# A change to a kernel

A Trainium2 kernel in Tile. Each change is traced through the code before it is run; then its result is given, and at the end why.

## The inputs

From the reference program:

~~~python
D_MODEL = 2048
BATCH = 1
SEQ = 256
DEPTH = 2
D_ATTN = D_MODEL
D_SSM = D_MODEL
D_MIX = D_ATTN + D_SSM
HEAD_DIM = 128
N_HEADS_ATTN = D_ATTN // HEAD_DIM
N_KV_GROUPS = 2
HEADS_PER_GROUP = N_HEADS_ATTN // N_KV_GROUPS
KV_WIDTH = N_KV_GROUPS * HEAD_DIM
CMP_BLOCK = 32
CMP_STRIDE = 16
CMP_RATIO = CMP_BLOCK // CMP_STRIDE
CMP_HIDDEN = 256
SLC_BLOCK = 64
N_SELECT = 16
WINDOW = 512
Q_BLOCK = 128
ROPE_THETA = 10000.0
NEG_INF = -1e30
SEL_FORCED = 1e4
SSM_HEAD_DIM = 64
N_HEADS_SSM = D_SSM // SSM_HEAD_DIM
N_SSM_GROUPS = 8
SSM_HEADS_PER_GROUP = N_HEADS_SSM // N_SSM_GROUPS
D_STATE = 128
CONV_WIDTH = 4
CONV_DIM = D_SSM + 2 * N_SSM_GROUPS * D_STATE
SSD_CHUNK = 256
PROJ_WIDTHS = (D_ATTN, KV_WIDTH, KV_WIDTH, KV_WIDTH, KV_WIDTH, KV_WIDTH, KV_WIDTH,
               3 * N_HEADS_ATTN, D_ATTN, CONV_DIM, N_HEADS_SSM, D_SSM)
D_PROJ = sum(PROJ_WIDTHS)
POS_OFFSET_MAX = 4096
kernel_name = "hymba_nsa_mamba2_hybrid"
_first_inputs = setup_inputs
~~~

## The kernel

This version passes the check below. Parts that the changes do not touch are left out, as marked.

~~~python
from contextlib import ExitStack
import numpy as np
import concourse.bacc as bacc
import concourse.bass as bass
import concourse.tile as tile
from concourse import mybir
from concourse._compat import with_exitstack
from concourse.bass_utils import run_bass_kernel_spmd
F32 = mybir.dt.float32
F32R = mybir.dt.float32r
I32 = mybir.dt.int32
AF = mybir.ActivationFunctionType
OP = mybir.AluOpType
SEQ, DM, DEPTH = 256, 2048, 2
NK = DM // 128
EPS = 1e-6
NEG = -1e30
O_Q, O_KC, O_VC, O_KS, O_VS, O_KW, O_VW = 0, 2048, 2304, 2560, 2816, 3072, 3328
O_GATE, O_ZA, O_X, O_B, O_C, O_DT, O_ZS = 3584, 3632, 5680, 7728, 8752, 9776, 9808
P_NW, P_CW, P_CB, P_DS, P_NA, P_NS = 0, 16, 144, 176, 192, 208
P_PE, P_DTB, P_AL, P_FN, NP_ = 224, 288, 320, 352, 368
C_ID, C_MK, C_M2, C_CM, C_RV, C_I4, C_IF, C_SG, NC_ = 0, 128, 512, 768, 800, 801, 833, 834, 835
NF = 4
WARM = (1, 2, 1, 1, 1, 1, 1, 0)
WAITS = [1, 0, 0, 4, 0, 2, 0, 0, 0, 2, 0, 2, 0, 0, 0, 1, 1, 2, 0, 0, 0, 1, 1, 0, 3, 3, 2, 2, 0, 2, 1, 1, 2, 1, 0, 1, 1, 1, 1, 4, 3, 1, 1, 3, 4, 0, 1, 0, 0, 4, 4, 2, 2, 0, 1, 2, 0, 2, 2, 0, 1, 1, 1, 3]
EN = 3
ROPE, SINW = 37, 2
W1S, W1N, W1B = 8, 2, 4
def coltiles():
    t = [("gd", 0)]
    for g in range(8):
        t += [("C", g), ("B", g), ("x", 2 * g), ("x", 2 * g + 1), ("z", 2 * g), ("z", 2 * g + 1)]
    t += [("kc", 0), ("kc", 1), ("vc", 0), ("vc", 1)]
    t += [("q", 0), ("q", 1), ("ks", 0), ("kw", 0), ("ks", 1), ("kw", 1)]
    t += [("vs", 0), ("vw", 0), ("vs", 1), ("vw", 1)]
    for p in range(8):
        if p < 7:
            t += [("q", 2 * p + 2), ("q", 2 * p + 3)]
        t += [("za", 2 * p), ("za", 2 * p + 1)]
    return t
COL0 = {"C": O_C, "B": O_B, "x": O_X, "z": O_ZS, "kc": O_KC, "vc": O_VC, "ks": O_KS,
        "kw": O_KW, "vs": O_VS, "vw": O_VW, "q": O_Q, "za": O_ZA}
def items():
    out = []
    n = 0
    s = None
    tiles = coltiles()
    out += [("p",) + t + (hf,) for hf in range(2) for t in tiles[:NF]]
    for kind, i in tiles[NF:]:
        for hf in range(2):
            out.append(("p", kind, i, hf))
            if kind == "kc" and s is None:
                s = 0
            if s is not None:
                s += 1
                while n < 32 and s >= W1S and n < (s - W1S + W1N) // W1N * W1B:
                    out.append(("w", n // 16, n % 16))
                    n += 1
    tail = out[-4:]
    del out[-4:]
    for half in range(2):
        for d in range(NK):
            out += [("o", d, 2 - 2 * half, half), ("o", d, 3 - 2 * half, half)]
            if half == 0 and d == 1:
                out += tail
    return out
ITEMS = items()
WITEMS = [it for it in ITEMS if it[0] != "w"]
NS = len(WITEMS)
NW1 = 32
@with_exitstack
def body(ctx: ExitStack, tc: tile.TileContext, wst, w1, xin, pos, w2, par, con, y):
    nc = tc.nc
    ACT, DVE, PE, POOL = nc.scalar, nc.vector, nc.tensor, nc.gpsimd
    RS, RA = 5, 1
    FIRST = ((0, 256), (256, 512), (512, 1024))
    NR, NH, NL, LH, LL = 5, 4, 4, 2, 2
    pp = ctx.enter_context(tc.tile_pool(name="pp", bufs=1))
    qq = ctx.enter_context(tc.tile_pool(name="qq", bufs=1, space=bass.MemoryType.PSUM))
    dd = ctx.enter_context(tc.tile_pool(name="dd", bufs=1, space=bass.MemoryType.DRAM))
    ctx.enter_context(tc.manual_schedule())
    cnt = [0]
    def sb(shape, tag, dt=F32, bufs=1):
        cnt[0] += 1
        return pp.tile(shape, dt, tag=tag, name=f"{tag}_{cnt[0]}", bufs=bufs)
    def pst(tag, shape=(128, 512), bufs=1):
        cnt[0] += 1
        return qq.tile(list(shape), F32, tag=tag, name=f"p{tag}_{cnt[0]}", bufs=bufs)
    def W(k):
        for _ in range(WAITS[k]):
            yield
    table = [None]
    def act(out, in_, f=AF.Copy, **kw):
        if f in (AF.Ln, AF.Exp) and table[0] != AF.Exp:
            ACT.preload_act_table_set("natural_log_exp_and_others")
            table[0] = AF.Exp
        elif f in (AF.Silu, AF.Sin):
            table[0] = f
        ACT.activation(out, in_, f, **kw)
    def tt(out, a, b, op):
        DVE.tensor_tensor(out, a, b, op=op)
    def stt(out, a, s, b, op0, op1):
        DVE.scalar_tensor_tensor(out, a, s, b, op0=op0, op1=op1)
    def f(ap):
        return ap.bitcast(F32)
    def lo(out, full, hi):
        tt(out, full, f(hi), OP.subtract)
    def mm(out, lhsT, rhs, start, stop):
        PE.matmul(out, lhsT, rhs, start=start, stop=stop, skip_group_check=True)
    def mm3(out, ah, al, bh, bl, start, stop):
        mm(out, ah, bh, start, False)
        mm(out, ah, bl, False, False)
        mm(out, al, bh, False, stop)
    raw, hi_t, lo_t = {}, {}, {}
    state = {"dma": 0, "hi": 0, "lo": 0}
    def pump_dma():
        while state["dma"] < min(state["lo"] + NR, DEPTH * NS):
            d = state["dma"]
            raw[d] = sb([128, 1024], "wr", bufs=NR)
            nc.sync.dma_start(raw[d], wst[d])
            state["dma"] += 1
    def split(i, part=1024):
        while state["hi"] < min(i + LH + 1, DEPTH * NS):
            j = state["hi"]
            state["hi"] += 1
            hi_t[j] = sb([128, 1024], "wh", F32R, bufs=NH)
            for c in range(0, 1024, part):
                act(hi_t[j][:, c:c + part], raw[j][:, c:c + part])
        while state["lo"] < min(i + LL + 1, DEPTH * NS):
            j = state["lo"]
            state["lo"] += 1
            lo_t[j] = sb([128, 1024], "wl", F32R, bufs=NL)
            for c in range(0, 1024, part):
                lo(lo_t[j][:, c:c + part], raw[j][:, c:c + part], hi_t[j][:, c:c + part])
            pump_dma()
    xw = sb([128, NK + NK * SEQ], "xT")
    nw0 = xw[:, 0:NK]
    xT = xw[:, NK:].rearrange("p (a b) -> p a b", a=NK)
    cst = sb([128, NC_], "con")
    prm = sb([128, NP_], "par")
    attn = sb([128, NK, SEQ], "att")
    reg = attn.rearrange("p a b -> p (a b)")
    posi = sb([128, SEQ], "sin").bitcast(I32)
    def pump_one():
        d = state["dma"]
        raw[d] = sb([128, 1024], "wr", bufs=NR)
        nc.sync.dma_start(raw[d], wst[d])
        state["dma"] += 1
    def load_x(a, b):
        c = NK + SEQ * a if a else 0
        nc.sync.dma_start(xw[:, c:NK + SEQ * b], xin[:, c:NK + SEQ * b])
    raw[0] = sb([128, 1024], "wr", bufs=NR)
    state["dma"] = 1
    for a, b in FIRST:
        nc.scalar.dma_start(raw[0][:, a:b], wst[0][:, a:b])
    load_x(0, 1)
    load_x(1, 4)
# ... lines 158 to 163 left out
    pump_one()
    nc.sync.dma_start(prm, par[0])
    nc.sync.dma_start(cst, con)
    pump_dma()
    ident = cst[:, C_ID:C_ID + 128]
    mk3 = cst[:, C_MK:C_MK + 384]
    ones = cst[:, C_MK + 128:C_MK + 256]
# ... lines 171 to 175 left out
    eps = sb([128, 1], "eps")
# ... lines 177 to 179 left out
    sq = [None]
    cosT = sb([128, SEQ], "cos")
    sinT = [None]
    def rope_tables():
        for _ in range(ROPE):
# ... lines 185 to 192 left out
        MG = 12582912.0
# ... lines 194 to 205 left out
        src = ang
# ... lines 207 to 210 left out
        PI = float(np.nextafter(np.float32(np.pi), np.float32(0)))
        DVE.tensor_scalar(r, r, PI, -PI, op0=OP.min, op1=OP.max)
        for _ in range(SINW):
            yield
        act(sn, r, AF.Sin)
        act(ang, r, AF.Sin, scale=0.5)
        yield
        tt(ang, ang, ang, OP.mult)
        yield
        DVE.tensor_scalar(cosT, ang, -2.0, 1.0, op0=OP.mult, op1=OP.add)
        yield
        DVE.tensor_scalar(sn, sn, cst[:, C_SG:C_SG + 1], None, op0=OP.mult)
    one = sb([128, 1], "one", F32R)
    onr = one.to_broadcast([128, 128])
    KT = [sb([128, 2, 2, 272], f"KT{g}", F32R) for g in range(2)]
    VC = [sb([96, 2, 128], f"VC{g}", F32R) for g in range(2)]
    PC = [None]
    for t in KT:
        POOL.memset(f(t[:, :, 0, 256:272]), 0.0)
    hd = sb([128, 2, 128], "hd")
    POOL.memset(hd, 0.0)
    hg = hd.rearrange("p b (g n) -> p b g n", g=2)
    cs = sb([128, 2, 32], "cs")
    dts = sb([128, 2, 32], "dts")
    gates = sb([128, 2, 48], "gates")
    def rms(srcs, n, v, y0, end=False, on=None, w=None):
        ps = pst("t", bufs=2)
        for j, a in enumerate(srcs):
            mm(ps[:, :256], ones if on is None else on, a, j == 0, j == len(srcs) - 1)
        yield from W(w[0]) if w else (None,)
        act(y0, ps[:, :256], AF.Ln, scale=1.0 / n, bias=eps)
        act(y0, y0, AF.Exp, scale=-0.5)
        if end:
            DVE.tensor_scalar(v, ps[:, :256], 1.0 / n, EPS, op0=OP.mult, op1=OP.add)
        else:
            act(v, ps[:, :256], AF.Identity, scale=1.0 / n, bias=eps)
        yield from W(w[1]) if w else (None,)
        stt(v, v, -0.5, y0, OP.mult, OP.mult)
        tt(v, v, y0, OP.mult)
        stt(v, v, 1.5, y0, OP.add, OP.mult)
    def sumsq(x_ap, first):
        if first:
            sq[0] = sb([128, 256], "SQ")
            act(sq[0], x_ap, AF.Square)
        else:
            t = sb([128, 256], "ev")
            act(t, x_ap, AF.Square)
            POOL.tensor_tensor(sq[0], sq[0], t, op=OP.add)
    sides = []
    pending = []
    def tick():
        for s in list(sides):
            try:
                next(s)
            except StopIteration:
                sides.remove(s)
    def after(fn):
        pending.append(fn)
    rr = [None]
    def rmul(dst):
        POOL.tensor_tensor(dst, dst, rr[0], op=OP.mult)
    def evac(ps, dst, mul=True):
        t = sb([128, 256], "ev")
        act(t, ps[:, 256:512])
        tt(dst, ps[:, :256], t, OP.add)
        if mul:
            rmul(dst)
    def scaled(src, wcol, dst):
        act(dst[:, :256], src, scale=wcol)
        stt(dst[:, 256:], src, wcol, f(dst[:, :256]), OP.mult, OP.subtract)
    def rope(u, c, s):
        n = u.shape[-1]
        t = sb([128, 256], "rt")
        t = t[:, :n] if len(u.shape) == 2 else t[:, :u.shape[1] * n].rearrange("p (a b) -> p a b", b=n)
        tt(t[0:64], u[64:128], s[64:128], OP.mult)
        tt(t[64:128], u[0:64], s[0:64], OP.mult)
        tt(u, u, c, OP.mult)
        tt(u, u, t, OP.add)
    wz = sb([128, 512], "za", F32R)
    DVE.memset(f(wz), 0.0)
    pz = pst("b2", (128, 1024))[:, 0:512]
    for _ in range(6):
        mm(pz, wz[:, 0:128], wz, True, True)
    h = [None] * NK
    def make_h(a, b):
        for k in range(a, b):
            h[k] = sb([128, 512], f"h{k}", F32R)
            scaled(xT[:, k], nw0[:, k:k + 1], h[k])
    state["hi"] = state["lo"] = 1
    hi_t[0] = sb([128, 1024], "wh", F32R, bufs=NH)
    lo_t[0] = sb([128, 1024], "wl", F32R, bufs=NL)
    for j, (a, b) in enumerate(FIRST):
        make_h((0, 1, 2)[j], (1, 2, 4)[j])
        act(hi_t[0][:, a:b], raw[0][:, a:b])
        lo(lo_t[0][:, a:b], raw[0][:, a:b], hi_t[0][:, a:b])
    make_h(4, 8)
    split(1 - LH)
    nc.gpsimd.dma_start(posi, bass.AP(tensor=pos.tensor, offset=pos.offset, ap=[[0, 128], [1, SEQ]]))
    xf = xT.rearrange("p a b -> p (a b)")
    def square(c):
        act(reg[:, c:c + 1024], xf[:, c:c + 1024], AF.Square)
    def first_slots(slot):
        if slot < 2:
            make_h(8 + 4 * slot, 12 + 4 * slot)
            square(1024 * slot)
        elif slot == 2:
            square(2048)
            tt(reg[:, 0:1024], reg[:, 0:1024], reg[:, 1024:2048], OP.add)
        elif slot == 3:
            square(3072)
            tt(reg[:, 0:1024], reg[:, 0:1024], reg[:, 2048:3072], OP.add)
        elif slot == 4:
            tt(reg[:, 0:1024], reg[:, 0:1024], reg[:, 3072:4096], OP.add)
            tt(reg[:, 0:512], reg[:, 0:512], reg[:, 512:1024], OP.add)
    sqs = [reg[:, 0:256], reg[:, 256:512]]
    for L in range(DEPTH):
        hn, sn = "hs"[L % 2], "sh"[L % 2]
        nxt = [None] * NK
        ms = [None] * NK
        V = [[None] * 2 for _ in range(2)]
        C = {}
        w1t = []
        def pump_w1(n):
            while len(w1t) < min(n, NW1):
                t = sb([128, 2, 256], "V", bufs=4)
                nc.sync.dma_start(t, w1[L * NW1 + len(w1t)])
                w1t.append(t)
        def gd_side(G):
            while not rr:
                yield
            rmul(G)
# ... lines 342 to 344 left out
            if L == 0:
                sides.append(rope_tables())
            yield from W(28)
            ps = pst("t", bufs=2).rearrange("p (a b) -> p a b", a=4)
            for b in range(2):
                PE.transpose(ps[:, b, :], G[:, b * 128:b * 128 + 128], ident)
            yield from W(29)
            x, e, z, q = (reg[:, 3584 + 64 * j:3648 + 64 * j].rearrange("p (a b) -> p a b", a=2) for j in range(4))
# ... lines 353 to 379 left out
            cT = sb([128, 256], "rt")[0:32]
            act(cT, ps[0:32, :256])
            cum = C["cum"] = dd.tile([32, 256], F32, tag="cum", name=f"cum_{L}", bufs=2)
# ... lines 383 to 395 left out
            DVE.tensor_scalar(gv[:, 0, :, 0], gv[:, 0, :, 0], rv, None, op0=OP.mult)
        def conv_side(U, dst, ct):
            while not rr:
                yield
# ... lines 400 to 410 left out
        def spread_side(g):
            while "cum" not in C:
                yield
            E = C["E", g] = sb([128, 1536], "B", bufs=2).rearrange("p (h l) -> p h l", h=4)
            cum = C["cum"]
            for to, a, b in ((0, 0, 256), (256, 128, 256)):
                src = bass.AP(tensor=cum.tensor, offset=cum.offset + 1024 * g + a,
                              ap=[[0, 128], [256, 4], [1, b - a]])
                nc.sync.dma_start(E[:, :, to:to + b - a], src)
        def ssm_side(g, CV):
# ... lines 421 to 442 left out
            E = C["E", g]
# ... lines 444 to 508 left out
        def build_U(u, g, kv):
            U = C["U", kv]
            pe = prm[:, P_PE + 32 * kv:P_PE + 32 * kv + 32]
            yield from W(43)
            DVE.tensor_copy(U[:, 16:32, g, 15], pe[:, 16:32])
            v = u.rearrange("p (c i) -> p i c", i=16)
            for r in range(2):
                n = 16 - r
                tt(U[:, r * 16:r * 16 + 16, g, 0:n], v[:, :, r:16],
                   pe[:, r * 16:r * 16 + 16, None].to_broadcast([128, 16, n]), OP.add)
        def cmp_side(kv, acc):
            s = sb([128, 256], "uu", bufs=3)
# ... lines 521 to 560 left out
        def k_side(u, g, b):
            yield from W(53)
            rope(u, cosT, sinT[0])
            yield from W(54)
            u = u.rearrange("p (a b) -> p a b", a=2)
            c = slice(128 * b, 128 * b + 128)
            act(KT[g][:, 0, :, c], u)
            yield from W(55)
            lo(KT[g][:, 1, :, c], u, KT[g][:, 0, :, c])
            C["nk"] = C.get("nk", 0) + 1
# ... lines 571 to 583 left out
        def q_side(u, i):
            yield from W(60)
            while C["py"] < 7:
                yield
            Q = C["Q", i] = sb([128, 2, 256], "Q", F32R, bufs=2)
            rope(u, cosT, sinT[0])
            yield from W(61)
            act(Q[:, 0], u)
            yield from W(62)
            lo(Q[:, 1], u, Q[:, 0])
            if i % 2:
                sides.append(att_side(i // 2, (C["Q", i - 1], Q)))
        SC = -float(128 ** -0.5)
        def att_side(p, Q):
# ... lines 598 to 601 left out
            A = sb([128, 1600], "A")
            S = A[:, 64:1600].rearrange("p (h c) -> p h c", h=2)
# ... lines 604 to 606 left out
            def scores(hh):
                s0 = pst("b1")
                for i, (a, b) in enumerate(((0, 0), (0, 1), (1, 0))):
                    mm(s0[:, :272], Q[hh][:, a, 0:128], kt[:, b, 0, :], i == 0, i == 2)
                s1 = pst("b2", (128, 1024))
                for i, (a, b) in enumerate(((0, 0), (0, 1), (1, 0))):
                    mm(s1[:, 0:272], Q[hh][:, a, 128:256], kt[:, b, 0, :], i == 0, i == 2)
                    mm(s1[:, 512:768], Q[hh][:, a, 128:256], kt[:, b, 1, 0:256], i == 0, i == 2)
                return s0, s1.rearrange("p (a b) -> p a b", a=2)
            def views(hh):
                s = S[:, hh]
                return [s[:, 0:128], s[:, 128:256], Sc[:, hh, 0],
                        s[:, 256:512].rearrange("p (a b) -> p a b", a=2),
                        s[:, 512:768].rearrange("p (a b) -> p a b", a=2), Sc[:, hh, 1]]
            def ttr(o, i, m, acc):
                DVE.tensor_tensor_reduce(out=o, in0=i, in1=m, op0=OP.add, op1=OP.min, scale=SC,
                                         scalar=3e38, accum_out=acc)
            def masked(hh, s0, s1):
                v = views(hh)
                ins = [(s0[:, 0:128], m2[:, 1]), (s0[:, 128:256], m2[:, 1]), (s0[:, 256:272], cm[:, 0]),
                       (s1[:, :, 0:128], m2), (s1[:, :, 128:256], m2), (s1[:, 0, 256:272], cm[:, 1])]
                for j, (i, m) in enumerate(ins):
                    ttr(v[j], i, m, nm[:, hh, j // 3, j % 3:j % 3 + 1])
            def expo(hh):
                v = views(hh)
                for j in range(6):
                    act(v[j], v[j], AF.Exp, scale=-1.0, bias=nm[:, hh, j // 3, j % 3:j % 3 + 1],
                        accum_out=sm[:, hh, j // 3, j % 3:j % 3 + 1])
# ... lines 635 to 662 left out
            PH = sb([128, 1536], "B", F32R, bufs=2)
            PL = sb([128, 1536], "B", F32R, bufs=2)
# ... lines 665 to 723 left out
                sq[0] = sb([128, 256], "SQ")
# ... lines 725 to 730 left out
                r = sb([128, 256], "uu", bufs=3)
                yield from rms([sq[0]], DM, r, sb([128, 256], "uu", bufs=3))
# ... lines 733 to 743 left out
                    C["prm"] = sb([128, NP_], "par")
                    nc.gpsimd.dma_start(C["prm"], par[L + 1])
        ma = [None] * NK
        def on_coltile(kind, i, ps):
            if kind == "gd":
                G = sb([128, 512], "za")[:, 0:256]
                evac(ps, G, False)
                sides.append(gd_side(G))
            elif kind in ("C", "B", "x"):
                g = i // 2 if kind == "x" else i
                if kind == "x":
                    assert C.get("cv", -1) >= g - 2
                if kind == "C":
                    if g % 2:
                        t = reg[:, 0:1536]
                    else:
                        if g == 0:
                            C["A"] = sb([128, 1600], "A")
                        t = C["A"][:, 0:1536]
                    C["CV"] = t.rearrange("p (a b) -> p a b", a=6)
                U = sb([128, 256], "uu", bufs=3)
                evac(ps, U, False)
                ct = {"C": 24 + i, "B": 16 + i, "x": i}[kind]
                s = {"C": 0, "B": 1, "x": 2 + i % 2}[kind]
                sides.append(conv_side(U, C["CV"][:, s], ct))
            elif kind == "z":
                evac(ps, C["CV"][:, 4 + i % 2])
                if i % 2:
                    sides.append(ssm_side(i // 2, C["CV"]))
                else:
                    sides.append(spread_side(i // 2))
            elif kind in ("kc", "vc"):
                if i == 0 and kind == "kc":
                    C["w2"] = sb([128, 4, 128], "za")
                    nc.gpsimd.dma_start(C["w2"], w2[L])
                    pump_w1(4)
                    for j, X in ((1, sb([128, 1600], "A")), (0, sb([128, 1536], "B", bufs=2))):
                        C["U", j] = X[:, 0:1024].rearrange("p (r g n) -> p r g n", r=32, g=2)
                u = sb([128, 256], "uu", bufs=3)
                evac(ps, u)
                sides.append(build_U(u, i, int(kind == "vc")))
            elif kind in ("ks", "kw", "vs", "vw"):
                u = sb([128, 256], "uu", bufs=3)
                evac(ps, u)
                sides.append((k_side if kind[0] == "k" else v_side)(u, i, int(kind[1] == "w")))
            elif kind == "q":
                if i == 0:
                    PC[0] = sb([96, 256], "PC", F32R)
                u = sb([128, 256], "uu", bufs=3)
                evac(ps, u)
                sides.append(q_side(u, i))
            elif kind == "za":
                if i % 2 == 0:
                    C["za", i // 2] = sb([128, 512], "za")
                z = C["za", i // 2]
                evac(ps, z[:, 256 * (i % 2):256 * (i % 2) + 256])
                if i % 2:
                    def zs(z=z, p=i // 2):
                        yield from W(63)
                        act(z, z, AF.Silu)
                        C["zs", p] = 1
                    sides.append(zs())
        slot = -1
        acc_of = {}
        for it in ITEMS:
            if it[0] == "w":
                kv, j = it[1], it[2]
                if j == 0:
                    C["acc"] = pst("b2", (128, 1024)) if kv == 0 else pst("o")
                acc = C["acc"]
                U = C["U", kv].rearrange("p r g n -> p r (g n)")
                rw = w1t[16 * kv + j]
                for m in range(2):
                    q = 2 * (j % 2) + m
                    mm(acc[32 * q:32 * q + 32, 0:256], U[:, 2 * j + m], rw[:, m], j < 2, j > 13)
                pump_w1(16 * kv + j + 5)
                if j == 15:
                    sides.append(cmp_side(kv, acc))
                    if kv:
                        C["w1v"] = 1
                continue
            slot += 1
            i = L * NS + slot
            if it[0] == "p":
                first, last = it[3] == 0, it[3] == 1
                src = h[8 * it[3]:8 * it[3] + 8]
            else:
                d, kq = it[1:3]
                first, last = kq % 2 == 0, kq % 2 == 1
                src = ms[8 * kq - 16:8 * kq - 8] if kq >= 2 else ma[8 * kq:8 * kq + 8]
            if first:
                acc_of[it[1:3] if it[0] == "p" else d] = (
                    pst("o") if slot == 1 else pst("b1") if slot == 3 else pst("pj", bufs=2))
            ps = acc_of[it[1:3] if it[0] == "p" else d]
            wh = hi_t[i].rearrange("p (k c) -> p k c", k=8)
            wl = lo_t[i].rearrange("p (k c) -> p k c", k=8)
            final = i == DEPTH * NS - 1
            n = 8 if final else 2 if it[0] == "p" and (L or slot) else 1
            for a in range(0, 8, n):
                for k in range(a, a + n):
                    mm(ps, wh[:, k], src[k], first and k == 0, False)
                for k in range(a, a + n):
                    mm(ps[:, 0:256], wl[:, k], src[k][:, 0:256], False, last and k == 7)
                if L == 0 and slot == 0:
                    for _ in range(WARM[a]):
                        mm(pz, wz[:, 0:128], wz, True, True)
            if slot == 3:
                for fn in pending:
                    fn()
                pending[:] = []
            split(i)
            if slot == 0:
                rr[:] = []
                rt_ = sb([128, 256], "rr")
                rgen = rms(sqs, DM, rt_, sb([128, 256], "uu", bufs=3))
            if L == 0:
                first_slots(slot)
            if slot == (0 if L else RS):
                next(rgen)
            if slot == (1 if L else RS + RA):
                next(rgen)
            if slot == (1 if L else RS + RA + 1):
                for _ in rgen:
                    pass
                rr.append(rt_)
            todo, pending[:] = list(pending), []
            for fn in todo:
                fn()
            tick()
            if last:
                if it[0] == "p":
                    after(lambda kind=it[1], j=it[2], ps=ps: on_coltile(kind, j, ps))
                else:
                    def fin(d=it[1], half=it[3], ps=ps):
                        tt(xT[:, d], xT[:, d], ps[:, 256:512], OP.add)
                        tt(xT[:, d], xT[:, d], ps[:, 0:256], OP.add)
                        if not half:
                            return
                        if d < NK - 1:
                            sumsq(xT[:, d], d == 0)
                        else:
                            t = sb([128, 256], "ev")
                            act(t, xT[:, d], AF.Square)
                            C["sqs"] = [sq[0], t]
                        if L + 1 < DEPTH:
                            nxt[d] = sb([128, 512], f"{sn}{d}", F32R)
                            scaled(xT[:, d], C["prm"][:, P_NW + d:P_NW + d + 1], nxt[d])
                        else:
                            act(xT[:, d], xT[:, d], scale=prm[:, P_FN + d:P_FN + d + 1])
                    after(fin)
        for fn in pending:
            fn()
        pending[:] = []
        while sides:
            tick()
        h, sqs = nxt, C["sqs"]
        if L + 1 < DEPTH:
            prm = C["prm"]
    r = sb([128, 256], "rr")
    for _ in rms(sqs, DM, r, sb([128, 256], "uu", bufs=3), True):
        pass
    for c, n in ((0, 1), (1, 1), (2, 2), (4, 2), (6, 2), (8, 2), (10, 2), (12, 2), (14, 2)):
        eng = POOL if c in (4, 10) else DVE
        x2 = xT[:, c:c + n]
        eng.tensor_tensor(x2, x2, r[:, None, :].to_broadcast([128, n, 256]), op=OP.mult)
        nc.sync.dma_start(y[:, c:c + n], x2)
def constants():
    c = np.zeros((128, NC_), np.float32)
    i = np.arange(128)
    tri = (i[:, None] <= i[None, :]).astype(np.float32)
    c[:, C_ID:C_ID + 128] = np.eye(128)
    c[:, C_MK:C_MK + 128] = tri
    c[:, C_MK + 128:C_MK + 256] = 1.0
    c[:, C_MK + 256:C_MK + 384] = tri
    c[:, C_M2 + 128:C_M2 + 256] = np.where(i[None, :] <= i[:, None], 0.0, NEG)
    for b in range(2):
        t = i + 128 * b
        n = np.arange(16)
        ok = (16 * n[None, :] + 31 <= t[:, None]) & (n[None, :] < 15)
        c[:, C_CM + 16 * b:C_CM + 16 * b + 16] = np.where(ok, 0.0, NEG)
    c[:, C_RV] = i >= 31
    for r in range(128):
        c[r, C_I4 + r % 32] = 1.0
    c[:, C_IF] = np.tile((10000.0 ** (-np.arange(64, dtype=np.float64) / 64)).astype(np.float32), 2)
    c[:, C_SG] = np.where(i < 64, 1.0, -1.0)
    return c
def pack_weights(w_in, w_out):
    out = np.empty((DEPTH * NS, 128, 1024), np.float32)
    for l in range(DEPTH):
        wi = w_in[l].reshape(2, 8, 128, -1)
        wo = w_out[l].reshape(4, 8, 128, -1)
        for n, it in enumerate(WITEMS):
            d3 = out[l * NS + n].reshape(128, 8, 128)
            if it[0] == "p":
                kind, i, hf = it[1:]
                if kind == "gd":
                    d3[:] = 0.0
                    d3[:, :, 0:48] = wi[hf][:, :, O_GATE:O_GATE + 48].transpose(1, 0, 2)
                    d3[:, :, 64:96] = wi[hf][:, :, O_DT:O_DT + 32].transpose(1, 0, 2)
                else:
                    c = COL0[kind] + 128 * i
                    d3[:] = wi[hf][:, :, c:c + 128].transpose(1, 0, 2)
            else:
                d, kq = it[1], it[2]
                d3[:] = wo[kq][:, :, 128 * d:128 * d + 128].transpose(1, 0, 2)
    return out
def pack_w1(w1k, w1v):
    w = np.stack([w1k, w1v], 1).reshape(DEPTH * NW1, 2, 128, 256)
    return np.ascontiguousarray(w.transpose(0, 2, 1, 3))
def cols(v):
    return v.reshape(-1, 128).T
def pack_params(norm_w, pe_k, pe_v, conv_w, conv_b, dt_bias, a_log, d_skip,
                norm_attn_w, norm_ssm_w, final_norm_w):
    p = np.zeros((DEPTH, 128, NP_), np.float32)
    for l in range(DEPTH):
        q = p[l]
        q[:, P_NW:P_NW + 16] = cols(norm_w[l])
        q[:, P_CW:P_CW + 128] = conv_w[l].reshape(4, 32, 128).transpose(2, 1, 0).reshape(128, 128)
        q[:, P_CB:P_CB + 32] = cols(conv_b[l])
        q[:, P_DS:P_DS + 16] = cols(np.repeat(d_skip[l], 64))
        q[:, P_NA:P_NA + 16] = cols(norm_attn_w[l])
        q[:, P_NS:P_NS + 16] = cols(norm_ssm_w[l])
        q[:, P_PE:P_PE + 32] = pe_k[l].T
        q[:, P_PE + 32:P_PE + 64] = pe_v[l].T
        q[:, P_DTB:P_DTB + 32] = dt_bias[l][None, :]
        q[:, P_AL:P_AL + 32] = a_log[l][None, :]
        q[:, P_FN:P_FN + 16] = cols(final_norm_w)
    return p
def layout(x, positions, norm_w, w_in, cmp_pe_k, cmp_w1_k, cmp_w2_k, cmp_pe_v, cmp_w1_v, cmp_w2_v,
           conv_w, conv_b, dt_bias, a_log, d_skip, norm_attn_w, norm_ssm_w, w_out, final_norm_w):
    A = lambda v: np.asarray(v)
    return [
        pack_weights(A(w_in), A(w_out)),
        pack_w1(A(cmp_w1_k), A(cmp_w1_v)),
        np.ascontiguousarray(np.concatenate([
            cols(A(norm_w)[0]), A(x)[0].T.reshape(NK, 128, SEQ).transpose(1, 0, 2).reshape(128, NK * SEQ)], 1)),
        np.ascontiguousarray(A(positions)[0]),
        np.ascontiguousarray(np.stack([A(cmp_w2_k), A(cmp_w2_v)], 1).reshape(DEPTH, 4, 128, 128).transpose(0, 2, 1, 3)),
        pack_params(A(norm_w), A(cmp_pe_k), A(cmp_pe_v), A(conv_w), A(conv_b),
                    A(dt_bias), A(a_log), A(d_skip), A(norm_attn_w), A(norm_ssm_w), A(final_norm_w)),
        constants(),
    ]
_NAMES = ("wst", "w1", "xin", "pos", "w2", "par", "con")
def kernel(**inputs):
    arrays = layout(**inputs)
    nc = bacc.Bacc("TRN2", target_bir_lowering=False, num_devices=1)
    aps = [nc.dram_tensor(n, a.shape, mybir.dt.from_np(a.dtype), kind="ExternalInput").ap()
           for n, a in zip(_NAMES, arrays)]
    y = nc.dram_tensor("y", (128, NK, SEQ), F32, kind="ExternalOutput").ap()
    with tile.TileContext(nc) as tc:
        body(tc, *aps, y)
    if not nc.is_finalized():
        nc.finalize()
    r = run_bass_kernel_spmd(nc, [dict(zip(_NAMES, arrays))], core_ids=[0])
    out = np.asarray(r.results[0]["y"])
    return np.ascontiguousarray(out.transpose(2, 1, 0).reshape(1, SEQ, DM))
~~~

## The check

Each version is built for the chip and then run in the instruction-level simulator with its race detector on. The run must end, and the outputs must be finite and agree with the reference within bounds. A version can fail by a data race, a semaphore race, a deadlock, NaN or inf, wrong values, a read of memory that it has not written, or a refusal by the build. The simulator fills memory that was never written with NaN and refuses most reads of bytes that still belong to an earlier tile. Tile gives a tile its slot at its first write; tiles of one tag take their slots in the order in which the code first writes them, while other ready work may be reordered; a deadlock over slots is found when the kernel is built. The race detector takes semaphore waits and drains, with what follows from them, as order. Queue order serves between TensorE's matmuls and transposes, except in the row-tile case below; on another engine it does not order a compute instruction's write after an earlier compute instruction's read, whatever the distance. It also counts as data races, when nothing orders them, two engines on one PSUM bank and 32-partition quadrant, reads included; two matmuls from different row tiles of one tiling mode into one bank and quadrant; and two Pool instructions in which different Q7 cores both read or both write the same 16 partitions, the cores being counted from each operand's start partition. A wait on an engine's compute instruction covers its earlier compute instructions. Most reads of SBUF or PSUM bytes last written under another tensor's name are refused, padding included.

## Change 1, to the kernel above

~~~diff
--- before.py
+++ after.py
@@ -18,7 +18,7 @@
 O_Q, O_KC, O_VC, O_KS, O_VS, O_KW, O_VW = 0, 2048, 2304, 2560, 2816, 3072, 3328
 O_GATE, O_ZA, O_X, O_B, O_C, O_DT, O_ZS = 3584, 3632, 5680, 7728, 8752, 9776, 9808
 P_NW, P_CW, P_CB, P_DS, P_NA, P_NS = 0, 16, 144, 176, 192, 208
-P_PE, P_DTB, P_AL, P_FN, NP_ = 224, 288, 320, 352, 368
+P_PE, P_DTB, P_AL, NP_ = 224, 288, 320, 352
 C_ID, C_MK, C_M2, C_CM, C_RV, C_I4, C_IF, C_SG, NC_ = 0, 128, 512, 768, 800, 801, 833, 834, 835
 NF = 4
 WARM = (1, 2, 1, 1, 1, 1, 1, 0)
@@ -59,9 +59,9 @@
     tail = out[-4:]
     del out[-4:]
     for half in range(2):
-        for d in range(NK):
-            out += [("o", d, 2 - 2 * half, half), ("o", d, 3 - 2 * half, half)]
-            if half == 0 and d == 1:
+        for cb in range(4):
+            out += [("o", cb, kp, half) for kp in range(8)]
+            if half == 0 and cb == 0:
                 out += tail
     return out
 ITEMS = items()
@@ -69,7 +69,7 @@
 NS = len(WITEMS)
 NW1 = 32
 @with_exitstack
-def body(ctx: ExitStack, tc: tile.TileContext, wst, w1, xin, pos, w2, par, con, y):
+def body(ctx: ExitStack, tc: tile.TileContext, wst, w1, xin, xtk, pos, w2, par, con, fin, y):
     nc = tc.nc
     ACT, DVE, PE, POOL = nc.scalar, nc.vector, nc.tensor, nc.gpsimd
     RS, RA = 5, 1
@@ -133,13 +133,14 @@
             for c in range(0, 1024, part):
                 lo(lo_t[j][:, c:c + part], raw[j][:, c:c + part], hi_t[j][:, c:c + part])
             pump_dma()
-    xw = sb([128, NK + NK * SEQ], "xT")
+    xw = sb([128, NK + NK * SEQ], "att")
     nw0 = xw[:, 0:NK]
-    xT = xw[:, NK:].rearrange("p (a b) -> p a b", a=NK)
+    reg = xw[:, NK:]
+    attn = reg.rearrange("p (a b) -> p a b", a=NK)
+    xt = sb([128, 2, DM], "xT")
+    sqr = xt.rearrange("p a b -> p (a b)")
     cst = sb([128, NC_], "con")
     prm = sb([128, NP_], "par")
-    attn = sb([128, NK, SEQ], "att")
-    reg = attn.rearrange("p a b -> p (a b)")
     posi = sb([128, SEQ], "sin").bitcast(I32)
     def pump_one():
         d = state["dma"]
@@ -233,29 +234,46 @@
     cs = sb([128, 2, 32], "cs")
     dts = sb([128, 2, 32], "dts")
     gates = sb([128, 2, 48], "gates")
-    def rms(srcs, n, v, y0, end=False, on=None, w=None):
+    def rms(srcs, n, v, y0, on=None, w=None):
         ps = pst("t", bufs=2)
         for j, a in enumerate(srcs):
             mm(ps[:, :256], ones if on is None else on, a, j == 0, j == len(srcs) - 1)
         yield from W(w[0]) if w else (None,)
         act(y0, ps[:, :256], AF.Ln, scale=1.0 / n, bias=eps)
         act(y0, y0, AF.Exp, scale=-0.5)
-        if end:
-            DVE.tensor_scalar(v, ps[:, :256], 1.0 / n, EPS, op0=OP.mult, op1=OP.add)
-        else:
-            act(v, ps[:, :256], AF.Identity, scale=1.0 / n, bias=eps)
+        act(v, ps[:, :256], AF.Identity, scale=1.0 / n, bias=eps)
         yield from W(w[1]) if w else (None,)
         stt(v, v, -0.5, y0, OP.mult, OP.mult)
         tt(v, v, y0, OP.mult)
         stt(v, v, 1.5, y0, OP.add, OP.mult)
-    def sumsq(x_ap, first):
-        if first:
-            sq[0] = sb([128, 256], "SQ")
-            act(sq[0], x_ap, AF.Square)
-        else:
-            t = sb([128, 256], "ev")
-            act(t, x_ap, AF.Square)
-            POOL.tensor_tensor(sq[0], sq[0], t, op=OP.add)
+    part = sb([128, 2, 4], "part")
+    def norm(tb, r):
+        b = sb([128, 4], "nrm", bufs=2)
+        tt(b[:, 0:1], part[:, tb, 0:1], part[:, tb, 1:2], OP.add)
+        tt(b[:, 0:1], b[:, 0:1], part[:, tb, 2:3], OP.add)
+        DVE.tensor_scalar(b[:, 0:1], b[:, 0:1], 1.0 / DM, EPS, op0=OP.mult, op1=OP.add)
+        yield
+        e, v, y0 = part[:, tb, 3:4], b[:, 1:2], b[:, 2:3]
+        act(y0, e, AF.Ln, scale=1.0 / DM, bias=b[:, 0:1])
+        act(y0, y0, AF.Exp, scale=-0.5)
+        stt(v, e, 1.0 / DM, b[:, 0:1], OP.mult, OP.add)
+        stt(v, v, -0.5, y0, OP.mult, OP.mult)
+        tt(v, v, y0, OP.mult)
+        stt(r, v, 1.5, y0, OP.add, OP.mult)
+    def spread_norm(dst):
+        r = sb([128, 2], "rt2")
+        gens = [norm(tb, r[:, tb:tb + 1]) for tb in range(2)]
+        for g in gens:
+            next(g)
+        for g in gens:
+            for _ in g:
+                pass
+        yield
+        ps = pst("b2", (128, 1024))
+        for tb in range(2):
+            mm(ps[:, 128 * tb:128 * tb + 128], r[:, tb:tb + 1].to_broadcast([128, 128]), ident, True, True)
+        yield
+        act(dst, ps[:, 0:256])
     sides = []
     pending = []
     def tick():
@@ -295,7 +313,7 @@
     def make_h(a, b):
         for k in range(a, b):
             h[k] = sb([128, 512], f"h{k}", F32R)
-            scaled(xT[:, k], nw0[:, k:k + 1], h[k])
+            scaled(attn[:, k], nw0[:, k:k + 1], h[k])
     state["hi"] = state["lo"] = 1
     hi_t[0] = sb([128, 1024], "wh", F32R, bufs=NH)
     lo_t[0] = sb([128, 1024], "wl", F32R, bufs=NL)
@@ -306,23 +324,22 @@
     make_h(4, 8)
     split(1 - LH)
     nc.gpsimd.dma_start(posi, bass.AP(tensor=pos.tensor, offset=pos.offset, ap=[[0, 128], [1, SEQ]]))
-    xf = xT.rearrange("p a b -> p (a b)")
     def square(c):
-        act(reg[:, c:c + 1024], xf[:, c:c + 1024], AF.Square)
+        act(sqr[:, c:c + 1024], reg[:, c:c + 1024], AF.Square)
     def first_slots(slot):
         if slot < 2:
             make_h(8 + 4 * slot, 12 + 4 * slot)
             square(1024 * slot)
         elif slot == 2:
             square(2048)
-            tt(reg[:, 0:1024], reg[:, 0:1024], reg[:, 1024:2048], OP.add)
+            tt(sqr[:, 0:1024], sqr[:, 0:1024], sqr[:, 1024:2048], OP.add)
         elif slot == 3:
             square(3072)
-            tt(reg[:, 0:1024], reg[:, 0:1024], reg[:, 2048:3072], OP.add)
+            tt(sqr[:, 0:1024], sqr[:, 0:1024], sqr[:, 2048:3072], OP.add)
         elif slot == 4:
-            tt(reg[:, 0:1024], reg[:, 0:1024], reg[:, 3072:4096], OP.add)
-            tt(reg[:, 0:512], reg[:, 0:512], reg[:, 512:1024], OP.add)
-    sqs = [reg[:, 0:256], reg[:, 256:512]]
+            tt(sqr[:, 0:1024], sqr[:, 0:1024], sqr[:, 3072:4096], OP.add)
+            tt(sqr[:, 0:512], sqr[:, 0:512], sqr[:, 512:1024], OP.add)
+    sqs = [sqr[:, 0:256], sqr[:, 256:512]]
     for L in range(DEPTH):
         hn, sn = "hs"[L % 2], "sh"[L % 2]
         nxt = [None] * NK
@@ -803,6 +820,22 @@
                         act(z, z, AF.Silu)
                         C["zs", p] = 1
                     sides.append(zs())
+        def out_norm(tb):
+            r = sb([128, 1], f"rt{tb}")
+            g = norm(tb, r)
+            for _ in g:
+                pass
+            for c in range(4):
+                a = xt[:, tb, 512 * c:512 * c + 512]
+                if c == 3:
+                    stt(a, a, r, fnw[:, 512 * c:512 * c + 512], OP.mult, OP.mult)
+                elif c == 2:
+                    DVE.tensor_scalar(a, a, r, None, op0=OP.mult)
+                else:
+                    act(a, a, scale=r)
+                if c in (1, 2, 3):
+                    b = 0 if c == 1 else 512 * c
+                    nc.sync.dma_start(y[:, tb, b:512 * c + 512], xt[:, tb, b:512 * c + 512])
         slot = -1
         acc_of = {}
         for it in ITEMS:
@@ -827,42 +860,117 @@
             if it[0] == "p":
                 first, last = it[3] == 0, it[3] == 1
                 src = h[8 * it[3]:8 * it[3] + 8]
+            if it[0] == "p":
+                if first:
+                    acc_of[it[1:3]] = pst("o") if slot == 1 else pst("b1") if slot == 3 else pst("pj", bufs=2)
+                ps = acc_of[it[1:3]]
+                wh = hi_t[i].rearrange("p (k c) -> p k c", k=8)
+                wl = lo_t[i].rearrange("p (k c) -> p k c", k=8)
+                n = 2 if L or slot else 1
+                for a in range(0, 8, n):
+                    for k in range(a, a + n):
+                        mm(ps, wh[:, k], src[k], first and k == 0, False)
+                    for k in range(a, a + n):
+                        mm(ps[:, 0:256], wl[:, k], src[k][:, 0:256], False, last and k == 7)
+                    if L == 0 and slot == 0:
+                        for _ in range(WARM[a]):
+                            mm(pz, wz[:, 0:128], wz, True, True)
+                split(i)
             else:
-                d, kq = it[1:3]
-                first, last = kq % 2 == 0, kq % 2 == 1
-                src = ms[8 * kq - 16:8 * kq - 8] if kq >= 2 else ma[8 * kq:8 * kq + 8]
-            if first:
-                acc_of[it[1:3] if it[0] == "p" else d] = (
-                    pst("o") if slot == 1 else pst("b1") if slot == 3 else pst("pj", bufs=2))
-            ps = acc_of[it[1:3] if it[0] == "p" else d]
-            wh = hi_t[i].rearrange("p (k c) -> p k c", k=8)
-            wl = lo_t[i].rearrange("p (k c) -> p k c", k=8)
-            final = i == DEPTH * NS - 1
-            n = 8 if final else 2 if it[0] == "p" and (L or slot) else 1
-            for a in range(0, 8, n):
-                for k in range(a, a + n):
-                    mm(ps, wh[:, k], src[k], first and k == 0, False)
-                for k in range(a, a + n):
-                    mm(ps[:, 0:256], wl[:, k], src[k][:, 0:256], False, last and k == 7)
-                if L == 0 and slot == 0:
-                    for _ in range(WARM[a]):
-                        mm(pz, wz[:, 0:128], wz, True, True)
+                cb, kp, half = it[1:]
+                src = ma if half else ms
+                if kp == 0:
+                    acc_of["o"] = ([pst("o"), pst("b1")] if half and cb % 2 else
+                                   [pst("pj", bufs=2), pst("pj", bufs=2)])
+                ps = acc_of["o"]
+                def block(kq, tb):
+                    j = i + kq - kp
+                    wh = hi_t[j].rearrange("p (k c) -> p k c", k=2)
+                    wl = lo_t[j].rearrange("p (k c) -> p k c", k=2)
+                    t = slice(128 * tb, 128 * tb + 128)
+                    u = slice(256 + 128 * tb, 384 + 128 * tb)
+                    for k in range(2):
+                        q = src[2 * kq + k]
+                        mm(ps[tb], q[:, t], wh[:, k], kq + k == 0, False)
+                        mm(ps[tb], q[:, t], wl[:, k], False, False)
+                        mm(ps[tb], q[:, u], wh[:, k], False, kq == 7 and k == 1)
+                x4 = xt.rearrange("p t (c n) -> p t c n", c=4)
+                def add(tb):
+                    a = x4[:, tb, cb]
+                    tt(a, a, ps[tb], OP.add)
+                    if half:
+                        t = sb([128, 512], "za")
+                        act(t, a, AF.Square, accum_out=part[:, tb, cb:cb + 1])
+                        if L + 1 == DEPTH and cb < 3:
+                            POOL.tensor_tensor(a, a, fnw[:, 512 * cb:512 * cb + 512], op=OP.mult)
+                def turn(cb=cb, nxt=nxt, P=C.get("prm")):
+                    yield
+                    pts = []
+                    for j in range(2):
+                        pt = pst("t", bufs=2)
+                        for d in range(2):
+                            for tb in range(2):
+                                PE.transpose(pt[:, 256 * d + 128 * tb:256 * d + 128 * tb + 128],
+                                             xt[:, tb, 512 * cb + 256 * j + 128 * d:512 * cb + 256 * j + 128 * d + 128],
+                                             ident)
+                        pts.append(pt)
+                    yield
+                    for j in range(4):
+                        d = 4 * cb + j
+                        nxt[d] = sb([128, 512], f"{sn}{d}", F32R)
+                        act(nxt[d][:, :256], pts[j // 2][:, 256 * (j % 2):256 * (j % 2) + 256],
+                            scale=P[:, P_NW + d:P_NW + d + 1])
+                    yield
+                    for j in range(4):
+                        d = 4 * cb + j
+                        stt(nxt[d][:, 256:], pts[j // 2][:, 256 * (j % 2):256 * (j % 2) + 256],
+                            P[:, P_NW + d:P_NW + d + 1], f(nxt[d][:, :256]), OP.mult, OP.subtract)
+                last4 = L + 1 == DEPTH and half and cb == 3 and kp > 3
+                if last4:
+                    if kp == 4:
+                        split(i + 1)
+                        for kq in range(4, 8):
+                            block(kq, 0)
+                            if kq == 4:
+                                split(i + 1)
+                        add(0)
+                        out_norm(0)
+                    block(kp, 1)
+                    if kp == 7:
+                        add(1)
+                        out_norm(1)
+                else:
+                    block(kp, 0)
+                    if kp == 7:
+                        add(0)
+                    block(kp, 1)
+                    split(i)
+                    if kp == 7:
+                        add(1)
+                        if half and L + 1 < DEPTH:
+                            sides.append(turn())
+                if L + 1 == DEPTH and half and cb == 0 and kp == 1:
+                    assert ma[15] is not None
+                    fnw = reg[:, 0:DM]
+                    nc.gpsimd.dma_start(fnw, bass.AP(tensor=fin.tensor, offset=fin.offset, ap=[[0, 128], [1, DM]]))
             if slot == 3:
                 for fn in pending:
                     fn()
                 pending[:] = []
-            split(i)
             if slot == 0:
                 rr[:] = []
                 rt_ = sb([128, 256], "rr")
-                rgen = rms(sqs, DM, rt_, sb([128, 256], "uu", bufs=3))
+                rgen = spread_norm(rt_) if L else rms(sqs, DM, rt_, sb([128, 256], "uu", bufs=3))
             if L == 0:
                 first_slots(slot)
+                if slot >= 20 and slot < 28 and slot % 2 == 0:
+                    c = (slot - 20) // 2
+                    nc.sync.dma_start(xt[:, :, 512 * c:512 * c + 512], xtk[:, :, 512 * c:512 * c + 512])
             if slot == (0 if L else RS):
                 next(rgen)
             if slot == (1 if L else RS + RA):
                 next(rgen)
-            if slot == (1 if L else RS + RA + 1):
+            if slot == (2 if L else RS + RA + 1):
                 for _ in rgen:
                     pass
                 rr.append(rt_)
@@ -870,43 +978,13 @@
             for fn in todo:
                 fn()
             tick()
-            if last:
-                if it[0] == "p":
-                    after(lambda kind=it[1], j=it[2], ps=ps: on_coltile(kind, j, ps))
-                else:
-                    def fin(d=it[1], half=it[3], ps=ps):
-                        tt(xT[:, d], xT[:, d], ps[:, 256:512], OP.add)
-                        tt(xT[:, d], xT[:, d], ps[:, 0:256], OP.add)
-                        if not half:
-                            return
-                        if d < NK - 1:
-                            sumsq(xT[:, d], d == 0)
-                        else:
-                            t = sb([128, 256], "ev")
-                            act(t, xT[:, d], AF.Square)
-                            C["sqs"] = [sq[0], t]
-                        if L + 1 < DEPTH:
-                            nxt[d] = sb([128, 512], f"{sn}{d}", F32R)
-                            scaled(xT[:, d], C["prm"][:, P_NW + d:P_NW + d + 1], nxt[d])
-                        else:
-                            act(xT[:, d], xT[:, d], scale=prm[:, P_FN + d:P_FN + d + 1])
-                    after(fin)
-        for fn in pending:
-            fn()
-        pending[:] = []
-        while sides:
-            tick()
-        h, sqs = nxt, C["sqs"]
+            if it[0] == "p" and last:
+                after(lambda kind=it[1], j=it[2], ps=ps: on_coltile(kind, j, ps))
+        h = nxt
         if L + 1 < DEPTH:
             prm = C["prm"]
-    r = sb([128, 256], "rr")
-    for _ in rms(sqs, DM, r, sb([128, 256], "uu", bufs=3), True):
-        pass
-    for c, n in ((0, 1), (1, 1), (2, 2), (4, 2), (6, 2), (8, 2), (10, 2), (12, 2), (14, 2)):
-        eng = POOL if c in (4, 10) else DVE
-        x2 = xT[:, c:c + n]
-        eng.tensor_tensor(x2, x2, r[:, None, :].to_broadcast([128, n, 256]), op=OP.mult)
-        nc.sync.dma_start(y[:, c:c + n], x2)
+            assert len(sides) == 1
+    assert not sides and not pending
 def constants():
     c = np.zeros((128, NC_), np.float32)
     i = np.arange(128)
@@ -931,7 +1009,7 @@
     out = np.empty((DEPTH * NS, 128, 1024), np.float32)
     for l in range(DEPTH):
         wi = w_in[l].reshape(2, 8, 128, -1)
-        wo = w_out[l].reshape(4, 8, 128, -1)
+        wo = w_out[l].reshape(2, 8, 2, 128, 4, 512)
         for n, it in enumerate(WITEMS):
             d3 = out[l * NS + n].reshape(128, 8, 128)
             if it[0] == "p":
@@ -944,8 +1022,8 @@
                     c = COL0[kind] + 128 * i
                     d3[:] = wi[hf][:, :, c:c + 128].transpose(1, 0, 2)
             else:
-                d, kq = it[1], it[2]
-                d3[:] = wo[kq][:, :, 128 * d:128 * d + 128].transpose(1, 0, 2)
+                cb, kp, half = it[1:]
+                out[l * NS + n].reshape(128, 2, 512)[:] = wo[1 - half, kp, :, :, cb].transpose(1, 0, 2)
     return out
 def pack_w1(w1k, w1v):
     w = np.stack([w1k, w1v], 1).reshape(DEPTH * NW1, 2, 128, 256)
@@ -953,7 +1031,7 @@
 def cols(v):
     return v.reshape(-1, 128).T
 def pack_params(norm_w, pe_k, pe_v, conv_w, conv_b, dt_bias, a_log, d_skip,
-                norm_attn_w, norm_ssm_w, final_norm_w):
+                norm_attn_w, norm_ssm_w):
     p = np.zeros((DEPTH, 128, NP_), np.float32)
     for l in range(DEPTH):
         q = p[l]
@@ -967,7 +1045,6 @@
         q[:, P_PE + 32:P_PE + 64] = pe_v[l].T
         q[:, P_DTB:P_DTB + 32] = dt_bias[l][None, :]
         q[:, P_AL:P_AL + 32] = a_log[l][None, :]
-        q[:, P_FN:P_FN + 16] = cols(final_norm_w)
     return p
 def layout(x, positions, norm_w, w_in, cmp_pe_k, cmp_w1_k, cmp_w2_k, cmp_pe_v, cmp_w1_v, cmp_w2_v,
            conv_w, conv_b, dt_bias, a_log, d_skip, norm_attn_w, norm_ssm_w, w_out, final_norm_w):
@@ -977,23 +1054,25 @@
         pack_w1(A(cmp_w1_k), A(cmp_w1_v)),
         np.ascontiguousarray(np.concatenate([
             cols(A(norm_w)[0]), A(x)[0].T.reshape(NK, 128, SEQ).transpose(1, 0, 2).reshape(128, NK * SEQ)], 1)),
+        np.ascontiguousarray(A(x)[0].reshape(2, 128, DM).transpose(1, 0, 2)),
         np.ascontiguousarray(A(positions)[0]),
         np.ascontiguousarray(np.stack([A(cmp_w2_k), A(cmp_w2_v)], 1).reshape(DEPTH, 4, 128, 128).transpose(0, 2, 1, 3)),
         pack_params(A(norm_w), A(cmp_pe_k), A(cmp_pe_v), A(conv_w), A(conv_b),
-                    A(dt_bias), A(a_log), A(d_skip), A(norm_attn_w), A(norm_ssm_w), A(final_norm_w)),
+                    A(dt_bias), A(a_log), A(d_skip), A(norm_attn_w), A(norm_ssm_w)),
         constants(),
+        np.ascontiguousarray(A(final_norm_w)),
     ]
-_NAMES = ("wst", "w1", "xin", "pos", "w2", "par", "con")
+_NAMES = ("wst", "w1", "xin", "xtk", "pos", "w2", "par", "con", "fin")
 def kernel(**inputs):
     arrays = layout(**inputs)
     nc = bacc.Bacc("TRN2", target_bir_lowering=False, num_devices=1)
     aps = [nc.dram_tensor(n, a.shape, mybir.dt.from_np(a.dtype), kind="ExternalInput").ap()
            for n, a in zip(_NAMES, arrays)]
-    y = nc.dram_tensor("y", (128, NK, SEQ), F32, kind="ExternalOutput").ap()
+    y = nc.dram_tensor("y", (128, 2, DM), F32, kind="ExternalOutput").ap()
     with tile.TileContext(nc) as tc:
         body(tc, *aps, y)
     if not nc.is_finalized():
         nc.finalize()
     r = run_bass_kernel_spmd(nc, [dict(zip(_NAMES, arrays))], core_ids=[0])
     out = np.asarray(r.results[0]["y"])
-    return np.ascontiguousarray(out.transpose(2, 1, 0).reshape(1, SEQ, DM))
+    return np.ascontiguousarray(out.transpose(1, 0, 2).reshape(1, SEQ, DM))
~~~

### Trace

1. Hunks in order.
- `P_FN` goes; `NP_` is 352.
- `items()`: output items become `("o", cb, kp, half)`, 4x8 per half; `tail` follows half 0, cb 0.
- `body` gains `xtk` and `fin`.
- `xw` takes tag "att", with `reg`/`attn` as views from column 16; new `xt` [128,2,2048] on tag "xT".
- `rms` loses `end`; `sumsq` goes; `part`, `norm`, `spread_norm` (bank "b2", tags "nrm", "rt2") come.
- `make_h` reads `attn`; the squares go to `sqr`.
- `out_norm` is new.
- The main loop: token-major output matmuls, `add`, `turn`, `fnw` in `reg`, `xtk` loads at slots 20 to 26.
- The final drain loop and final norm go; host packing and `y` shape follow.

2. Item counts. Before, each half held 16*2 = 32 items; now 4*8 = 32. `NS` is unchanged. `tail` is the last 4 p items (za 14 and za 15, both halves). Before they came after d=1, that is after 4 output items; now they come after 8.

3. Host packing: `wo = w_out[l].reshape(2, 8, 2, 128, 4, 512)`; w_out[l] is 4096 x 2048, and 2*8*2*128 = 4096. `wo[1 - half, kp, :, :, cb]` has shape (2,128,512), as integers 1-half, kp and cb with slices between: basic indexing only, so order stays (2,128,512). Transposed to (128,2,512). half 0 takes rows 2048 and up, the SSM part, and `src = ma if half else ms` agrees. Before, kq 2,3 for half 0 used `ms`. Consistent.

4. The block: `wh` is [128,2,512], `q[:, t]` is hi of tokens [128,128], `u` is the lo part at 256+. Three products: hi*wh, hi*wl, lo*wh. Output `ps[tb]` is [128,512], one bank. First `start` is `kq + k == 0`, stop at kq 7, k 1. These are values of ms/ma as F32R tiles [128,512], as before.

5. PSUM tags. Before: pj 2, b1 1, b2 2 banks, o 1, t 2 = 8 banks. Unchanged tags. For cb with half 0: pj, pj. half 1 and odd cb: o and b1. Is attention using o and b1 while half 0 runs? Half 1 starts after `ma[15]` presumably. Slot order on reuse: cb even half 1 takes pj; the tail tiles in half 0 come between cb 0 and cb 1: two pj tiles for za 14, za 15. cb 0 pj tiles are read by `add(0)`, `add(1)` immediately at kp 7, in program order before the tail. za 14's evac goes through `after`, run the next slot. At the slot where za 15 last part finishes, `after` pends; the next item is ("o",1,0,0), which allocates two pj tiles and emits matmuls before pending is executed. The pj tags: za14 takes slot A, za15 slot B. o cb1 takes A (za14 evac'd already: emitted in za15's first slot), then B (za15's evac has not been emitted). `pst("pj")` for ps[1] at kp 0: first write `block(0,1)` at that slot is emitted before `todo` runs `on_coltile("za",15)`, whose evac reads za15's tile. Does this deadlock or corrupt?

6. Examine that closely. How did the passing code do for p items? After the first four tiles and up to the tail, tile n is first at slot 2n, last at 2n+1; after at slot 2n+1 end; pending is executed in slot 2n+2 after its matmuls, when tile n+1 takes the other buffer: bufs 2 suffice. In the changed code, at item ("o",1,0,0), both buffers are claimed in one slot: `block(kp, 0)` writes ps[0], `block(kp, 1)` writes ps[1], before `for fn in todo`. The tile scheduler under `manual_schedule`: the first write of ps[1] needs za15's release, which depends on its accessors, among them the later emitted evac. PE then waits for ACT and DVE to read za15. Those reads are later in code order but on ACT and DVE queues, and za15's matmuls are earlier in PE order. A cycle arises only if evac waits on something later on PE.

7. Does something on ACT/DVE block before evac? Between, in emission order, comes `split(i)` with ACT and DVE work: hi for item i+2 into "wh" with 4 buffers. hi_t[i+2] takes the slot of hi_t[i-2], whose readers are PE matmuls of item i-2, earlier than item i. lo_t[i+2] likewise follows lo_t[i-2]. So these do not wait on block(kp,1) of item i. Then `todo` evac: `t = sb("ev")`, act reads ps, then tt and `rmul` on Pool. "ev" has one slot, earlier users are evacs emitted earlier. Nothing there waits for PE of item i, except side work emitted before in earlier ticks. Sides such as att_side at earlier ticks wait on PE instructions emitted earlier. So no hardware cycle exists; PE stalls for the evac.

8. Question: can the builder express that, with the new tile's first write emitted before the last read of the old one? Releases are generated per tile from all accessors, and the slot is given at the first write; the scheduler picks instructions whose needs are satisfied. Under `manual_schedule` the printed text does not define ordering across engines. If each engine keeps its own program order, PE stalls until the evac is scheduled, and the evac's inputs are ready, so it proceeds.
The passing code has the same shape: at its half 0, an "o" item pair takes pj with first at one slot, and the previous `fin` runs a slot later while the other buffer is used; never two claims before a read. The "uu" tiles with 3 slots are no clear parallel. The Trainium notes on releases make the wait follow from all accessors whatever the emission position, so no cycle is visible here.

9. The earlier edge: the first "o" item, half 0 cb 0. Without the tail, the p items before it end with za 13's last. At ("o",0,0,0) both pj slots are claimed while the za 13 evac is pending: same pattern. PE waits for that evac, which is independent of item i on PE. At this slot `split(i)` is emitted before evac; same reasoning. ACT order: split's ACT needs "wr" DMA for i+2; fine.

10. `ms` at half 0 needs all SSM norms ready; the old code used ms[0:8] at first slot as well as ms[8:16] at the second, so list entries existed by slot 2; now kp 0 needs only ms[0:2]. Looser. `ma` at half 1: before, kq 0 used ma[0:8] and kq 1 ma[8:16] at once; half 0 took 32 + tail slots in both. The tail was after 4 output slots and now after 8, so 24 output slots remain instead of 28 for the last attention pair to finish: q_side/att_side for p=7 ticks. q 14, 15 come earlier; za 14,15 are in the tail; `zs` has W(63) = 3 yields. att_side lines are left out in part. `assert ma[15] is not None` at half 1, cb 0, kp 1 only in the last layer; the code would crash on None at trace for `q[:, t]` if late. With kp k needing ma[2k], only ma[0..1] are needed at once, ma[14] at kp 7 and layer 1 asserts ma[15] at kp 1. The deliberate assert suggests it was met; the lines are not printed.

11. Tag "att" versus xw. `xw` = 16+4096 floats; `reg` = 4096 columns from 16. `attn` initially is x transposed; first use of `reg` for scratch afterwards (gd_side at 3584.., CV at `reg[:, 0:1536]` for odd g) overwrites x^T after make_h is done: h[8..15] made at slots 0 and 1, squares at slots 0 to 3. gd's side runs when `rr` is filled, slot 7. Same tensor, so dependencies track. `nw0` is used only at L 0. Good.

12. `sqr` aliases xt under the same tile; `sqs = [sqr[:, 0:256], sqr[:, 256:512]]` read by rms at slot 5 (first next emits the matmuls). xtk loads at slots 20, 22, 24, 26 overwrite `xt[:, :, 512*c:...]`: both tb, 4 loads cover all 2048 columns. The same name; waits are generated. First `add` comes far later. "rms" operates at slots 5, 6, 7 for L 0. Fine.

13. `part`: columns 0..2 and 3 written by the four cb ACTs with `accum_out`. `norm`: b0 = p0+p1, +p2, /DM + EPS; then Ln(scale*e + b0). Then v = e/DM + b0; Newton: v*-0.5*y0*y0 + 1.5, times y0. `stt(v, v, -0.5, y0, mult, mult)`, then times y0, then (v+1.5)*y0 = r. Correct. `bias=b[:, 0:1]` is a pointer, legal. The scale is immediate. accum_out semantics: sum along the free dim; overwriting is relied on by `expo` with `sm` too.

14. `act(t, a, AF.Square, accum_out=...)` uses t of tag "za" [128,512]. bufs 1. Who else holds "za" then? `C["za", p]` tiles during attention, all used by half 1. After layer 0's half 1, next layer's `G` takes "za". Ordered. In L 0 half 1, last attention pair's za must be read before; att ends before `ma` is complete. The first "za" square comes at cb 0 kp 7, after ma[15] is needed at kp 7. Its release depends on earlier reads. Good.

15. fnw: `reg[:, 0:DM]` DMA'd at half 1 cb 0 kp 1 after the asserts; attn's readers are earlier (ma made from attn). The first use is the Pool multiply at cb 0 kp 7, after the DMA. `out_norm` uses cb 3's fnw in stt. For c 0 and 1 `act(a, a, scale=r)` and c 2 DVE: their columns already multiplied by fnw in `add`. But `add`'s Pool multiply runs on `a` after Square on ACT: tracked. For cb 3 no Pool multiply. y out: c=1 stores 0:1024, c=2 1024:1536, c=3 1536:2048. Complete.

16. last4: cb 3, half 1, L 1. At kp 0..3 normal: block(kp,0), block(kp,1), split(i) making hi/lo to i+2. At kp 3, i = NS*2-5; split gives to i+2, i.e. items for kp 4, 5. At kp 4: `split(i + 1)` makes up to i+3 with kp=4's index: while hi < min(i+1+3, end): j up to i+3, hence kp 7 included? i is kp 4; kp 7 is i+3. After kp 3's split (index i-1), hi made to (i-1)+2 = i+1. split(i+1) makes j < i+4, so i+2 and i+3. hi_t[i+2] takes hi_t[i-2]'s slot and hi_t[i+3] takes hi_t[i-1]'s; both are already read in emitted blocks. Four buffers hold kp 4..7. The loop reads all with tb 0, the second split does nothing. Then block(kp,1) at kp 4..7 in turn reads hi_t[j] still live. Good. `split` also calls pump_dma; bounded by DEPTH*NS. Raw for i+3: state["lo"]+5 pumped. Good.

17. last4 banks: cb 3, half 1: `o` and `b1`. `add(0)` reads ps[0] (o) while PE writes ps[1] in b1: distinct banks. In half 1, cb 2 uses pj.

18. `turn` at L 0, half 1: appended to sides at kp 7 before the slot's `tick()`, so the tick runs it to the first yield. Next tick: transposes into "t" two tiles (bufs 2). Next: acts; next: stt. For cb 3 turn appended at the last slot, ticked once; `assert len(sides) == 1`. Then L=1 slot 0: p item `src = h[0:8]` with h = nxt; needs nxt[0..7], written by cb 0,1 turns: done. `nxt=nxt` bound by default; `sn` is a closure not bound! In `turn`, `f"{sn}{d}"` reads body's `sn`; for cb 3 the turn body runs during L=1, when `sn = "sh"[1] = "h"`. At L 0: `hn, sn = "hs"[0], "sh"[0]` = "h","s". So nxt[12..15] get tags h12..h15 rather than s12..s15.

19. Consequence of that. What are tags "h{d}" and "s{d}" used for? ma and ms presumably use `hn`/other tags in lines left out; in L 0 h tiles are h0..h15, and nxt would be s0..s11 plus h12..h15. In L 0, `ms`, `ma` perhaps: one takes hn tags after h is dead (h dead after the p tail). ms is read in half 0 and ma in half 1, while nxt goes to "s" tags, so ms held "s" and ma "h" probably. During L 0's tail of half 0, h is still needed, so ms cannot be in "h" — ms in "s" and ma in "h" or similar. The cb 3 nxt in h12..15 then needs ma[12..15] released: L 0's half 1 blocks are done, all emitted. In L 1: hn = "s", sn = "h". ms in L 1 takes "h" tags, allocated before L 1's tail p items have finished reading h. If ms[12..15] in L 1 take "h12".."h15" while h[12..15] (now in those same slots) are still read by later p items (tail at half 0), then ms[12] can be written only after tail reads h[12]; but half 0 cb 0 reads ms[12..15] (kp 6, 7) on PE before the tail p items. That would be a PE cycle: block on ms[12] precedes the tail on PE.

20. How is `sn` evaluated? The generator's body runs lazily; `sn` is a local of `body` and a cell variable of `turn`, so reading happens at resume. The cb 3 generator: appended in the last slot of L 0, `tick()` runs to the first `yield` (nothing done). L 1 sets `hn, sn` at its start before any tick. Its ticks at slot 0 (transposes) and slot 1 (`sb(... f"{sn}{d}")`). So indeed tags h12..h15. Meanwhile src for slot 1: `h[8:16]` is needed at item 1 of L 1? The first p items are `for hf in range(2) for t in tiles[:NF]`, so slots 0..3 are hf 0 (h[0:8]) and slots 4.. hf 1. nxt[12..15] exist from slot 1. Fine there.

21. Do ms tiles use "h" in L 1? The lines that create `ms[...]` and `ma[...]` lie in 444–508 and 665–743, not printed. `hn` and `sn` are both defined, so both are used; `hn` has no printed use, and old `fin` used `sn` for nxt. In old code nxt[d] with `sn` tag was written in half 1, when ms is dead and ma alive, so ma is in `hn` (h dead after the tail) and ms in `sn`: with single-slot tags, old nxt in "s" while ma is read needs ma outside `sn`, and ma's place among printed pools can hardly be another. ms must coexist with h in old code too (ms[0:16] read before the tail that reads h), so ms is not in `hn`. ms in `sn` matches everything, though the naming line is unseen.

22. With ms[12] on tag h12 in L 1, its first write waits for release of nxt[12], whose last readers are the tail p items with hf 1, on PE after the cb 0 kp 6 block that reads ms[12]. PE order is kept, so a cycle: ms write waits tail, tail sits behind block, block waits ms write. That is a deadlock found at build.

23. Weighing. All other numerics, banks and stores close. The late-bound `sn` in the cb 3 `turn` is definite from printed lines; the tag of ms is inferred from `hn, sn` and the removed `fin`. The forecast is a slot deadlock in layer 1, met at build.

Verdict before the run: it deadlocks (chance of passing: 17 in 100).

### Result

The version deadlocked.

~~~text
DeadlockException: Deadlock detected!
Tile h12_1923_11351 (needed by I-11353, InstActivation from kernel.py::99) is waiting for a slot of tag 'h12' of pool 'pp' (bufs=1); all of that tag's slots are held by h12_1414_8241.
Tile wr_1927_11375 (needed by I-11376, InstDMACopy from kernel.py::120) is waiting for a slot of tag 'wr' of pool 'pp' (bufs=5); all of that tag's slots are held by wr_1893_11205, wr_1898_11239, wr_1903_11271, wr_1907_11302, wr_1913_11330.
If the tiles on a line above must be live at the same time, raise bufs= for their tag or give some of them another tag.
  line 1072, in kernel: with tile.TileContext(nc) as tc:
~~~

## Trying a fix

Steps 18 to 22 found this. `h12_1414_8241` is likely the misnamed `nxt[12]`, and `h12_1923_11351` layer 1's `ms[12]`. Its ACT write I-11353 likely blocks later `split` work, so `wr_1927_11375` waits and projections cannot release 1414. `turn` must bind `sn` when created.

~~~diff
--- before.py
+++ after.py
@@ -904,5 +904,5 @@
                         if L + 1 == DEPTH and cb < 3:
                             POOL.tensor_tensor(a, a, fnw[:, 512 * cb:512 * cb + 512], op=OP.mult)
-                def turn(cb=cb, nxt=nxt, P=C.get("prm")):
+                def turn(cb=cb, nxt=nxt, P=C.get("prm"), sn=sn):
                     yield
                     pts = []
~~~

With `sn` bound, `nxt[12]` to `nxt[15]` take tags s12 to s15 like the first twelve, so layer 1's writes to h12 no longer wait for its own projections. Their slots were likely last read in layer 0's half 0. No space is added. The remaining risk is a hidden fault in the double "pj" claim, the final norm or the left-out lines, none of which shows a clear conflict. Chance of passing: 84 in 100.

The patched version passed the check.

The run confirms that binding `sn` when `turn` is created removes the deadlock, and that the double claims of "pj" and the new final norm, which the forecast named as risks, pass the check; the patched version was not run on a chip. The patch cures the fault for the check, and gives up no overlap and no part of the change. The reading of 1923 as `ms[12]` and the blocked `split` work rest on left-out lines.

## Why change 1 failed

A Python generator or nested function reads a name of the enclosing function when the line that uses the name runs, while a default is fixed at definition. `cb`, `nxt` and `P` were bound that way; `sn` was not. In the kernel before the change, `fin` also read `sn` late, but the layer's closing `for fn in pending` ran it before `hn, sn` changed. The change removed that drain and lets one `turn` cross into layer 1.

On a chip. The build stops while the instructions are being ordered, so no program exists and nothing reaches a chip.

The trace in hindsight. The verdict was right, and by the true cause. Steps 18 and 20 decided it: `sn` is read late, giving h12 to h15. Steps 21 and 22 inferred the tag of `ms` from unprinted lines, and the message's second tile on "h12" supports that. Step 22 closes the cycle at the tail; the stalled "wr" tile suggests that the build stopped earlier, with weight splits behind the waiting activation on ScalarE.

Step 8 is wrong that the passing code "has the same shape": as the same step then says, that code never claims both "pj" slots before the pending read. Its doubt, and step 9's, is settled: the patched version keeps those double claims of "pj" and passes. Step 10's doubt about `ma` being ready is settled too, since its assert held.

To carry over. When a change lets a generator or a deferred function run after the enclosing loop has rebound its names, check every name it reads late, tag names included, against the value it will have at resume.
